# A change to a kernel

A Trainium2 kernel in raw Bass. Each change is traced through the code before it is run; then its result is given, and at the end why.

## The inputs

From the reference program:

~~~python
D_MODEL = 1024
BATCH = 1
SEQ = 256
DEPTH = 2
HEAD_DIM = 64
SB_HEADS = (3 * D_MODEL) // (8 * HEAD_DIM)
FOX_HEADS = (3 * D_MODEL) // (8 * HEAD_DIM)
SB_DIM = SB_HEADS * HEAD_DIM
FOX_DIM = FOX_HEADS * HEAD_DIM
POOL_WINDOWS = (2, 4, 8, 16)
POOL_DIM = D_MODEL // 4
POOL_GROUP = POOL_DIM // len(POOL_WINDOWS)
MIX_DIM = SB_DIM + FOX_DIM + POOL_DIM
SPLIT_POINTS = [SB_DIM, 2 * SB_DIM, 3 * SB_DIM,
                3 * SB_DIM + FOX_DIM, 3 * SB_DIM + 2 * FOX_DIM, 3 * SB_DIM + 3 * FOX_DIM,
                3 * SB_DIM + 3 * FOX_DIM + FOX_HEADS]
C_IN = 3 * SB_DIM + 3 * FOX_DIM + FOX_HEADS + POOL_DIM
Q_BLOCK = 128
MEM_LEN = 256
XA_HEADS = 4
XA_HEAD_DIM = D_MODEL // XA_HEADS
D_FF = ((8 * D_MODEL // 3 + 255) // 256) * 256
N_EXPERTS = 8
TOP_K = 2
MOE_BLOCK = 256
N_DENSE = (DEPTH + 1) // 2
N_MOE = DEPTH // 2
EPS = 1e-6
kernel_name = 'hymba_sb_fox_pool_moe_trunk'
_drawn_inputs = setup_inputs
def setup_inputs(seed: int = 0) -> dict:
    key = jax.random.key(seed)
    ks = jax.random.split(key, 26)
    f32 = jnp.float32
    def nrm(k, shape, fan_in):
        return jax.random.normal(k, shape, f32) * (fan_in ** -0.5)
    def gain(k, shape):
        return 1.0 + 0.05 * jax.random.normal(k, shape, f32)
    return {
        'x': jax.random.normal(ks[0], (BATCH, SEQ, D_MODEL), f32),
        'mem': jax.random.normal(ks[1], (BATCH, MEM_LEN, D_MODEL), f32),
        'mix_norm_pre': gain(ks[2], (DEPTH, D_MODEL)),
        'mix_norm_post': gain(ks[3], (DEPTH, D_MODEL)),
        'w_in': nrm(ks[4], (DEPTH, D_MODEL, C_IN), D_MODEL),
        'b_forget': 2.0 + 0.5 * jax.random.normal(ks[5], (DEPTH, FOX_HEADS), f32),
        'pool_w': nrm(ks[6], (DEPTH, len(POOL_WINDOWS), POOL_GROUP, POOL_GROUP), POOL_GROUP),
        'pool_scale': 1.0 + 0.1 * jax.random.normal(ks[7], (DEPTH, POOL_DIM), f32),
        'w_out': nrm(ks[8], (DEPTH, MIX_DIM, D_MODEL), MIX_DIM),
        'xa_norm_pre': gain(ks[9], (DEPTH, D_MODEL)),
        'xa_norm_post': gain(ks[10], (DEPTH, D_MODEL)),
        'mem_norm': gain(ks[11], (DEPTH, D_MODEL)),
        'xa_wq': nrm(ks[12], (DEPTH, D_MODEL, D_MODEL), D_MODEL),
        'xa_wkv': nrm(ks[13], (DEPTH, D_MODEL, 2 * D_MODEL), D_MODEL),
        'xa_wo': nrm(ks[14], (DEPTH, D_MODEL, D_MODEL), D_MODEL),
        'ffn_norm_pre': gain(ks[15], (DEPTH, D_MODEL)),
        'ffn_norm_post': gain(ks[16], (DEPTH, D_MODEL)),
        'dense_w_gate': nrm(ks[17], (N_DENSE, D_MODEL, D_FF), D_MODEL),
        'dense_w_up': nrm(ks[18], (N_DENSE, D_MODEL, D_FF), D_MODEL),
        'dense_w_down': nrm(ks[19], (N_DENSE, D_FF, D_MODEL), D_FF),
        'router_w': nrm(ks[20], (N_MOE, D_MODEL, N_EXPERTS), D_MODEL),
        'moe_w_gate': nrm(ks[21], (N_MOE, N_EXPERTS, D_MODEL, D_FF), D_MODEL),
        'moe_w_up': nrm(ks[22], (N_MOE, N_EXPERTS, D_MODEL, D_FF), D_MODEL),
        'moe_w_down': nrm(ks[23], (N_MOE, N_EXPERTS, D_FF, D_MODEL), D_FF),
    }
def setup_inputs(seed=0):
    import zlib
    import numpy as np
    out = dict(_drawn_inputs(seed))
    spreads = {}
    factors = {}
    for name, (base, spread) in spreads.items():
        noise = np.random.default_rng([zlib.crc32(name.encode()), seed]).standard_normal(out[name].shape)
        drawn = base * np.exp(spread * noise) if base else spread * noise
        out[name] = __import__('jax').numpy.asarray(drawn.astype(out[name].dtype))
    for name, factor in factors.items():
        out[name] = (out[name] * factor).astype(out[name].dtype)
    return out
~~~

## The kernel

This version passes the check below. Parts that the changes do not touch are left out, as marked.

~~~python
from contextlib import ExitStack, nullcontext
import numpy as np
import concourse.bass as bass
from concourse import mybir
ALU = mybir.AluOpType
ACT = mybir.ActivationFunctionType
AX_X = mybir.AxisListType.X
F32 = mybir.dt.float32
F32R = mybir.dt.float32r
I32 = mybir.dt.int32
U32 = mybir.dt.uint32
P = 128
D = 1024
SEQ = 256
DEPTH = 2
KT = D // P
TT = SEQ // P
HD = 64
HEADS = 6
# ... lines 20 to 27 left out
EXPERTS = 8
# ... lines 29 to 32 left out
BANKS = 8
LOW = -1.0e30
TRI = P + SEQ
# ... lines 36 to 42 left out
HALF_BLOCK = P // 2
# ... lines 44 to 67 left out
C_IDENT, C_TRI, C_NEG, C_ONES = 0, 128, 256, 384
C_STRICT, C_MIN, C_CAUSAL = 640, 1024, 1408
C_IOTA, C_INV, C_EPS, C_TWICE, C_FOLD, C_END = 1792, 2048, 2560, 2561, 2689, 2817
# ... lines 71 to 92 left out
def build(nc, a, out, consts_dram):
    with ExitStack() as ctx:
        def sb(name, shape, dt=F32):
            return ctx.enter_context(nc.sbuf_tensor(name, shape, dt))
        def sem(name):
            return ctx.enter_context(nc.semaphore(name))
        banks = ctx.enter_context(nc.psum_tensor("banks", [P, BANKS, HALF], F32))
# ... lines 100 to 103 left out
        rows = sb("rows", [P, 2, 2 * KT * SEQ], F32R)
        res = sb("res", [P, TT, D])
# ... lines 106 to 111 left out
        count_i = sb("count_i", [P, EXPERTS], I32)
        topi = sb("topi", [P, TT, 8], U32)
        poolw = sb("poolw", [P, DEPTH, 2, P])
        w_forget = sb("w_forget", [P, DEPTH, KT, HEADS])
        with ExitStack() as before_experts:
            xn = before_experts.enter_context(nc.sbuf_tensor("xn", [P, TT, D], F32))
            phase = before_experts.enter_context(nc.sbuf_tensor("phase", [P, 9 * D], F32))
        xn_low = sb("xn_low", [P, TT, D], F32R)
        xn_high = sb("xn_high", [P, TT, D], F32R)
# ... lines 121 to 126 left out
        ones = cst[:, C_ONES:C_ONES + SEQ]
        strict = cst[:, C_STRICT:C_STRICT + TRI]
        low_min = cst[:, C_MIN:C_MIN + TRI]
        causal = cst[:, C_CAUSAL:C_CAUSAL + TRI]
        iota = cst[:, C_IOTA:C_IOTA + SEQ]
# ... lines 132 to 143 left out
        def plain(t):
            return t.bitcast(F32)
# ... lines 146 to 168 left out
        gpre = after_heads[:, 0:D]
# ... lines 170 to 190 left out
        logits = view(small, 32, TT, 8)
        top = view(small, 48, TT, 8)
        topf = view(small, 64, TT, 8)
        first = view(small, 80, TT, 8)
        second = view(small, 96, TT, 8)
        chosen = view(small, 112, TT, 8)
        gate = view(small, 144, TT, 8)
        rank = view(small, 160, TT, 8)
        gap = view(small, 192, TT)
        egap = view(small, 194, TT)
        gate1 = view(small, 196, TT)
        gate2 = view(small, 198, TT)
# ... lines 203 to 205 left out
        up_to_half = view(small, 304, 8)
        past_half = view(small, 312, 8)
# ... lines 208 to 219 left out
        dve_step = sem("dve_step")
        pool_step = sem("pool_step")
        tile_full = sem("tile_full")
# ... lines 223 to 246 left out
        gpre_in, router_ready = sem("gpre_in"), sem("router_ready")
        row_gained, row_high, row_low = sem("row_gained"), sem("row_high"), sem("row_low")
# ... lines 249 to 252 left out
        gap_ready, gap_exp = sem("gap_ready"), sem("gap_exp")
        chosen_ready = sem("chosen_ready")
        rank_full, rank_ready = sem("rank_full"), sem("rank_ready")
        place_ready, place_g_ready = sem("place_ready"), sem("place_g_ready")
        gathered, x_ready = sem("gathered"), sem("x_ready")
        spread_full, spread_ready = sem("spread_full"), sem("spread_ready")
        sum_full, sum_added = sem("sum_full"), sem("sum_added")
# ... lines 260 to 262 left out
        def after(layer, stage):
            return tile(layer, stage, COUNT[stage] - 1) + 1
# ... lines 265 to 276 left out
        def wait_used(eng, layer, c, r):
# ... lines 278 to 283 left out
            if p < PIECES:
                stage, i = PIECE_TILES[p]
                eng.wait_ge(tile_full, tile(layer, stage, i + 1) + 1)
# ... lines 287 to 292 left out
        def split_tile(layer, stage, i):
# ... lines 294 to 298 left out
            for j in range(2):
                d = 2 * i + j
                g = GAIN_OF[stage] + KT * layer + d
                high, low = (mix_high, mix_low) if stage == "xaT" else (x_high, x_low)
# ... lines 303 to 347 left out
        def tokens_of(eng, e):
            return eng.value_load(count_i[0:1, e:e + 1], min_val=0, max_val=SEQ)
        def experts(eng, name, do):
            for e in range(EXPERTS):
                tokens = tokens_of(eng, e)
                eng.br_cond(tokens < HALF_BLOCK + 1, f"{name}_one{e}", f"{name}_more{e}")
                with nc.body(f"{name}_one{e}", valid_engines=[eng.engine]):
                    ahead = do(e, 1)
# ... lines 356 to 375 left out
        def _(sp):
# ... lines 377 to 396 left out
            def columns(c, src):
# ... lines 398 to 469 left out
        def _(pool):
            steps = [0]
            def chain(ins):
                steps[0] += 1
                ins.then_inc(pool_step, 1)
                pool.wait_ge(pool_step, steps[0])
# ... lines 476 to 488 left out
            for layer in range(DEPTH):
                wait_moved(pool, after(layer, "mixT"))
                chain(pool.memset(flat_xn[:, 0:(HEADS + 1) * SEQ], 0.0))
                for h in range(HEADS):
                    chain(pool.tensor_scalar(decay_q[32:32 + HEADS, h, :], ones[32:32 + HEADS, :],
                                             ident[32:32 + HEADS, 32 + h:33 + h], None, ALU.mult))
                pool.memset(decay_k[0:HEADS, :], 1.0).then_inc(decay_set, 1)
                pool.wait_ge(decay_set, layer + 1)
                chain(pool.memset(u_pad[:, :, 0:PAD], 0.0))
                wait_moved(pool, after(layer, "u"))
                for c in range(2):
                    u = u_pad[:, c, :]
                    end = PAD + SEQ
                    def wider(dst, src, shift):
                        lo = 2 * shift - 1
                        chain(pool.tensor_tensor(dst[:, lo:end], src[:, lo:end], src[:, lo - shift:end - shift], ALU.add))
# ... lines 505 to 509 left out
                    for half, src in enumerate((run_a, run_b)):
                        rows = slice(64 * half, 64 * half + 64)
                        chain(pool.tensor_tensor(pool_r[rows, c, :], src[rows, PAD:end], inv_count[rows, c, :], ALU.mult))
                        ins = pool.tensor_tensor(pool_r[rows, c, :], pool_r[rows, c, :], u[rows, PAD:end], ALU.subtract)
                        chain(ins)
                pool.engine_nop().then_inc(pool_ready, 1)
# ... lines 516 to 529 stand in the diff
                    g = gate[:, t, e:e + 1]
                    wide = place_g[:, t, :].rearrange("p (b h s) -> p b h s", b=2, h=2)
                    slots = iota.rearrange("p (b h s) -> p b h s", b=2, h=2)
                    pool.tensor_scalar(wide[:, :, 0, :], slots[:, :, 0, :], rank[:, t, e:e + 1], g, ALU.is_equal, ALU.mult)
                    for b in range(2):
                        ins = pool.tensor_scalar(wide[:, b, 1, :], slots[:, b, 1, :], rank_twice[:, b, t, e:e + 1], g,
                                                 ALU.is_equal, ALU.mult)
                    ins.then_inc(place_g_ready, 1)
            def places(e):
                pool.wait_ge(gathered, KT * e)
                for t in range(TT):
                    pool.tensor_scalar(place[:, t, :], iota, rank[:, t, e:e + 1], chosen[:, t, e:e + 1],
                                       ALU.is_equal, ALU.mult).then_inc(place_ready, 1)
            pool.wait_ge(rank_ready, 2)
            for e in range(EXPERTS):
                gated_places(e)
                if e + 1 < EXPERTS:
                    places(e + 1)
        @block.scalar
        def _(act):
            steps = [0]
            def chain(ins):
                steps[0] += 1
                ins.then_inc(act_step, 1)
                act.wait_ge(act_step, steps[0])
            def move(out_, in_, scale=1.0):
                return act.activation(out_, in_, ACT.Copy, scale=scale)
            def split(layer, c, r=0):
                wait_used(act, layer, c, r)
                act.wait_ge(raw_in[c % RAW], (r + c // RAW + 1) * (16 * PIECE_DMAS))
                move(w_high[:, c % SPLIT, :], raw[:, c % RAW, :]).then_inc(high_ready, 1)
            def rms(n, src, arrived):
                for t in range(TT):
                    arrived(t)
                    act.activation(xn[:, t, :], src[:, t, :], ACT.Square,
# ... lines 565 to 568 left out
                pair = slice(2 * n, 2 * n + 2)
                chain(act.activation(stats[:, 1, pair], stats[:, 0, pair], ACT.Ln, bias=eps, scale=1.0 / D))
                act.activation(stats[:, 2, pair], stats[:, 1, pair], ACT.Exp, scale=-0.5).then_inc(rms_ready, 1)
# ... lines 572 to 577 left out
                rms(norm(layer, 2 * q), h_res, arrived)
            def post(layer, q):
                def arrived(t):
                    if q < 2:
                        wait_moved(act, after(layer, ("out", "xo")[q]))
                    elif layer == 0:
# ... lines 584 to 590 stand in the diff
                if splits(layer, stage):
                    act.wait_ge(tile_full, n + 1)
                    for dst, src, gain, _ in split_tile(layer, stage, i):
                        ins = move(dst, src, gain)
                    ins.then_inc(tile_high, 1)
                elif MOVER[n] == 0:
                    act.wait_ge(tile_full, n + 1)
                    plain_tile(move, layer, stage, i).then_inc(tile_act, 1)
            def memory(layer):
                rms(norm(layer, 0) + 1, mem_n, lambda t: act.wait_ge(mem_in, 16 * (layer + 1)))
            def take_all(layer, stage, start=0, stop=BANKS, last_split=True):
# ... lines 602 to 612 left out
            def heads(layer):
                for i in range(HEADS + 2):
# ... lines 615 to 626 left out
                    if 1 <= i <= HEADS:
                        j, n = i - 1, HEADS * layer + i - 1
                        act.wait_ge(sb_logw, n + 1)
                        act.activation(sb_w[:, j % 2, :], sb_w[:, j % 2, :], ACT.Exp).then_inc(sb_wt, 1)
                        act.wait_ge(fox_turned, n + 1)
                        move(fox_pT[:, j % 2, :], banks[:, 5, 0:TRI]).then_inc(fox_pt, 1)
                    if i >= 2 and i % 2 == 1:
                        pair = (i - 3) // 2
                        act.wait_ge(sb_out, HEADS * layer + 2 * pair + 2)
                        move(mix_high[:, pair, :], banks[:, 7, 0:SEQ]).then_inc(sb_high, 1)
                        act.wait_ge(fox_out, HEADS * layer + 2 * pair + 2)
                        move(mix_high[:, PAIRS + pair, :], banks[:, 6, 0:SEQ]).then_inc(fox_high, 1)
            def xa_heads(layer):
                for i in range(XH + 2):
# ... lines 641 to 650 left out
                    if 1 <= i <= XH:
                        j, n = i - 1, XH * layer + i - 1
                        act.wait_ge(xa_turned, n + 1)
                        move(x_pT[:, j % 2, :], banks[:, 2 + j % 2, :]).then_inc(xa_pt, 1)
# ... lines 655 to 659 left out
            def turned(n, blocks):
                act.wait_ge(hidden_turned, n + 1)
                move(hT_high[:, :, 0:blocks * P], turned_bank[:, :, 0:blocks * P]).then_inc(hT_half, 1)
# ... lines 663 to 675 left out
            def take_output(layer, c, r, y, blocks):
                act.wait_ge(mixed, r * RAW + (c + 1 - before_mixer(layer)))
                move(*halves_of_output(y, blocks)[0]).then_inc(y_act, 1)
# ... lines 679 to 687 left out
            def take_gathered(e, tokens, columns, at):
                def some(groups):
                    for d in columns:
                        act.wait_ge(gathered, KT * e + d + 1)
                        dst = rows[:, e % 2, d * 2 * SEQ:(d + 1) * 2 * SEQ].rearrange("p (s h) -> p h s", h=2)
                        src = banks[:, at(d), :].rearrange("p (h s) -> p h s", h=2)
                        some_slots = slice(0, groups * HALF_BLOCK)
                        move(dst[:, :, some_slots], src[:, :, some_slots]).then_inc(x_ready, 1)
                with act.If(tokens < HALF_BLOCK + 1):
                    some(1)
                with act.Else():
                    some(GROUPS)
            def ahead(c):
                c += SPLIT
                if c < c_moe + MIXER * EXPERTS:
                    wait_mixed(act, c - SPLIT)
                    act.wait_ge(raw_in[c % RAW], (c // RAW + 1) * (16 * PIECE_DMAS))
                    move(w_high[:, c % SPLIT, :], raw[:, c % RAW, :]).then_inc(high_ready, 1)
            def expert(e, groups):
# ... lines 707 to 713 left out
                def take_silu(s):
                    if stacked:
                        act.wait_ge(gate_whole, WIDE_STEPS * e + s + 1)
                    else:
                        wait_mixed(act, piece(e, "gate", s, of_step(s) - 1))
# ... lines 719 to 721 left out
                def take_turned(s):
                    act.wait_ge(hidden_turned, step_at(e, s) + 1)
                    src = turned_of(s, blocks)
                    move(eT_high[:, 0:2 * of_step(s), 0:blocks * P], src).then_inc(hT_half, 1)
# ... lines 726 to 768 left out
                move(*halves_of_output(y_sb, blocks)[0]).then_inc(y_act, 1)
# ... lines 770 to 772 left out
            for layer in range(DEPTH):
# ... lines 774 to 776 left out
                if layer == 0:
                    act.wait_ge(tile_full, 1)
                    move(gcols[:, :], banks[:, 0, 0:G_ROWS]).then_inc(tile_act, 1)
# ... lines 780 to 786 left out
                wait_moved(act, after(layer, "f"))
# ... lines 788 to 807 left out
                take_all(layer, "xo", last_split=False)
                post(layer, 1)
                split_behind(layer, "xo")
                pre(layer, 2)
                take_all(layer, "ffT")
                c = first_piece(layer) + PIECES
# ... lines 814 to 826 stand in the diff
            for t in range(TT):
                act.wait_ge(h_ready, TT * (3 * DEPTH - 1) + t + 1)
                act.dma_start(out[0, t * P:(t + 1) * P, :], h_res[:, t, :]).then_inc(out_done, 16)
            act.wait_ge(out_done, TT * 16)
        @block.vector
        def _(dve):
            steps = [0]
            def chain(ins):
                steps[0] += 1
                ins.then_inc(dve_step, 1)
                dve.wait_ge(dve_step, steps[0])
            def inv_rms(n, t):
                return stats[:, 2, 2 * n + t:2 * n + t + 1]
            def pre(layer, q):
                n = norm(layer, 2 * q)
                dve.wait_ge(rms_ready, n + 1)
                for t in range(TT):
                    dve.tensor_scalar(xn[:, t, :], h_res[:, t, :], inv_rms(n, t), None, ALU.mult).then_inc(xn_ready, 1)
            def post(layer, q):
                n, p = norm(layer, 2 * q + 1), 3 * layer + q
                dve.wait_ge(gpost_in, 16 * (p + 1))
                for t in range(TT):
                    dve.wait_ge(squared, TT * n + t + 1)
                    dve.tensor_tensor(res[:, t, :], res[:, t, :], gpost, ALU.mult).then_inc(gained, 1)
                dve.wait_ge(gained, TT * (p + 1))
                dve.wait_ge(rms_ready, n + 1)
                for t in range(TT):
                    dve.scalar_tensor_tensor(out=h_res[:, t, :], in0=res[:, t, :], scalar=inv_rms(n, t),
                                             in1=h_res[:, t, :], op0=ALU.mult, op1=ALU.add).then_inc(h_ready, 1)
            def move(out_, in_, scale=1.0):
                return dve.tensor_scalar(out_, in_, scale, None, ALU.mult)
            def low(out_, in_, high, gain=None):
                if gain is None:
                    return dve.tensor_tensor(out_, in_, plain(high), ALU.subtract)
                return dve.scalar_tensor_tensor(out=out_, in0=in_, scalar=gain, in1=plain(high), op0=ALU.mult,
                                                op1=ALU.subtract)
            def split(layer, c, r=0):
                dve.wait_ge(high_ready, r * RAW + (c + 1))
                low(w_low[:, c % SPLIT, :], raw[:, c % RAW, :], w_high[:, c % SPLIT, :]).then_inc(low_ready, 1)
            def take(layer, stage, i):
# ... lines 867 to 872 left out
                elif MOVER[n] == 1:
                    dve.wait_ge(tile_full, n + 1)
                    plain_tile(move, layer, stage, i).then_inc(tile_dve, 1)
            def memory(layer):
                n = norm(layer, 0) + 1
                dve.wait_ge(rms_ready, n + 1)
                for t in range(TT):
                    dve.tensor_scalar(mem_n[:, t, :], mem_n[:, t, :], inv_rms(n, t), None, ALU.mult).then_inc(mem_ready, 1)
# ... lines 881 to 892 left out
            def decay(layer):
                fl, fa, fc = (forget[0:HEADS, r, :] for r in range(3))
                wait_moved(dve, after(layer, "f"))
# ... lines 896 to 903 left out
                dve.tensor_scalar(decay_k[32:32 + HEADS, :], fc, -1.0, None, ALU.mult).then_inc(decay_ready, 1)
            def heads(layer):
                for i in range(HEADS + 2):
                    if i < HEADS:
# ... lines 908 to 915 left out
                        dve.tensor_scalar(fox_nmax[:, i % 2, :], fox_max[:, i % 2, :], -1.0, None,
                                          ALU.mult).then_inc(fox_masked, 1)
# ... lines 918 to 920 left out
                        dve.tensor_tensor(sb_keep[:, i % 2, :], sb_keep[:, i % 2, :], strict, ALU.mult).then_inc(sb_kept, 1)
# ... lines 922 to 933 left out
                    if i >= 2 and i % 2 == 1:
                        pair = (i - 3) // 2
                        dve.wait_ge(sb_high, PAIRS * layer + pair + 1)
                        low(mix_low[:, pair, :], banks[:, 7, 0:SEQ], mix_high[:, pair, :]).then_inc(sb_mix, 1)
                        dve.wait_ge(fox_high, PAIRS * layer + pair + 1)
                        low(mix_low[:, PAIRS + pair, :], banks[:, 6, 0:SEQ], mix_high[:, PAIRS + pair, :]).then_inc(fox_mix, 1)
            def xa_heads(layer):
                for i in range(XH + 2):
                    if i < XH:
# ... lines 943 to 946 left out
                        dve.tensor_scalar(x_nmax[:, i % 2, :], x_max[:, i % 2, :], -1.0, None, ALU.mult).then_inc(xa_max, 1)
# ... lines 948 to 960 left out
            def product(c, r, n, blocks):
# ... lines 962 to 964 left out
                dve.tensor_tensor(hidden.rearrange("p b f -> p (b f)")[:, cols],
                                  silu_g.rearrange("p b f -> p (b f)")[:, cols],
                                  banks[:, 5, cols], ALU.mult).then_inc(hidden_ready, 1)
            def turned(n, blocks):
                dve.wait_ge(hT_half, n + 1)
                low(*(t[:, :, 0:blocks * P] for t in (hT_low, turned_bank, hT_high))).then_inc(hT_ready, 1)
# ... lines 971 to 979 left out
            def take_output(layer, c, r, y, blocks):
                dve.wait_ge(mixed, r * RAW + (c + 1 - before_mixer(layer)))
                move(*halves_of_output(y, blocks)[1]).then_inc(y_dve, 1)
            def find_places(e):
                for t in range(TT):
                    dve.tensor_scalar(place[:, t, :], iota, rank[:, t, e:e + 1], chosen[:, t, e:e + 1],
                                      ALU.is_equal, ALU.mult).then_inc(place_ready, 1)
# ... lines 987 to 994 left out
            def ahead(c):
                c += SPLIT
                if c < c_moe + MIXER * EXPERTS:
                    dve.wait_ge(high_ready, c + 1)
                    low(w_low[:, c % SPLIT, :], raw[:, c % RAW, :], w_high[:, c % SPLIT, :]).then_inc(low_ready, 1)
            def add_share(e, i):
# ... lines 1001 to 1007 stand in the diff
                    dve.wait_ge(silu_ready, step_at(e, s) + 1)
                    if stacked:
                        dve.wait_ge(up_whole, WIDE_STEPS * e + s + 1)
                    else:
                        wait_mixed(dve, piece(e, "up", s, of_step(s) - 1))
                    both, at = inner[:, 0:blocks, 0:width(s)], bank_of(1, s, 0, blocks)
                    dve.tensor_tensor(both, both, banks[:, at:at + blocks, 0:width(s)], ALU.mult).then_inc(hidden_ready, 1)
                def take_turned(s):
                    dve.wait_ge(hT_half, step_at(e, s) + 1)
                    src, parts = turned_of(s, blocks), slice(0, 2 * of_step(s))
                    for b in range(blocks):
                        if stacked and b == blocks - 1:
                            second = slice(b * P + HALF_BLOCK, (b + 1) * P)
                            high = eT_high[:, parts, second]
                            ins = low(high, src[:, :, second], high)
                        else:
                            cols = slice(b * P, (b + 1) * P)
                            ins = low(eT_low[:, parts, cols], src[:, :, cols], eT_high[:, parts, cols])
                    ins.then_inc(hT_ready, 1)
                for s in range(WIDE_STEPS):
# ... lines 1028 to 1030 left out
                    if two:
                        ahead(piece(e, "gate", s, 0))
                    if blocks == 1 and s:
                        take_turned(s - 1)
                    ahead(piece(e, "gate", s, of_step(s) - 1))
# ... lines 1036 to 1038 left out
                    if two:
                        ahead(piece(e, "up", s, 0))
                    ahead(piece(e, "up", s, of_step(s) - 1))
# ... lines 1042 to 1045 left out
                    if s:
                        for i in range(2):
                            ahead(piece(e, "down", s - 1, i))
                hint = dve.mark_branch_hint_location() if groups == 1 else None
                take_turned(WIDE_STEPS - 1)
                wait_mixed(dve, piece(e, "down", WIDE_STEPS - 1))
# ... lines 1052 to 1085 stand in the diff
                    for b, shifted in enumerate((up_to_half, past_half)):
# ... lines 1087 to 1092 stand in the diff
                if layer:
                    split(layer - 1, first_piece(layer) - 1 + SPLIT)
                if layer == 0:
                    dve.wait_ge(tile_act, 1)
                take_all(layer, "mixT")
                if layer == 0:
# ... lines 1099 to 1104 left out
                if layer == 0:
                    for k in range(KT):
                        g = G_FF + KT * (DEPTH - 1) + k
                        ins = dve.tensor_scalar(router[:, k, :], router[:, k, :], gcols[:, g:g + 1], None, ALU.mult)
# ... lines 1109 to 1122 left out
                take_all(layer, "xo", last_split=False)
                post(layer, 1)
                pre(layer, 2)
                split_behind(layer, "xo")
                take_all(layer, "ffT")
                c = first_piece(layer) + PIECES
# ... lines 1129 to 1137 stand in the diff
                post(layer, 2)
        @block.tensor
        def _(pe):
            def bank(n):
                if n >= BANKS:
                    m = n - BANKS
                    pe.wait_ge((tile_act, tile_dve)[MOVER[m]], MOVER[:m + 1].count(MOVER[m]))
                return banks[:, n % BANKS, :]
# ... lines 1146 to 1148 left out
            def product(dst, stay, move, start, stop, stacked=False):
                if stacked:
                    pe.matmul(dst, stay[0], move[0], start=start, stop=False, skip_group_check=True)
                    return pe.matmul(dst, stay[0], move[1], start=False, stop=stop, skip_group_check=True)
                pe.matmul(dst, stay[0], move[0], start=start, stop=False, skip_group_check=True)
                pe.matmul(dst, stay[0], move[1], start=False, stop=False, skip_group_check=True)
                return pe.matmul(dst, stay[1], move[0], start=False, stop=stop, skip_group_check=True)
# ... lines 1156 to 1160 left out
            def turn_stage(layer, stage, src, ready, count):
                pe.wait_ge(ready, count)
                for i in range(COUNT[stage]):
# ... lines 1164 to 1168 left out
                    ins.then_inc(tile_full, 1)
            def pieces(layer, stage, tokens=None, x=x_parts):
                for i in range(COUNT[stage]):
# ... lines 1172 to 1183 left out
                    for k in range(KT):
                        if tokens is None:
                            stay, move = parts(wt, every, k, cols), parts(x, every, k, every)
                        else:
                            stay, move = parts(tokens, every, k, cols), parts(wt, every, k, every)
                        ins = product(dst, stay, move, k == 0, k == KT - 1)
                    ins.then_inc(tile_full, 1)
            def heads(layer):
                wait_moved(pe, after(layer, "v"))
                pe.wait_ge(decay_ready, layer + 1)
                for i in range(HEADS + 2):
                    if i < HEADS:
                        rows, c, n = slice(HD * (i % 2), HD * (i % 2) + HD), i // 2, HEADS * layer + i
# ... lines 1197 to 1200 left out
                        for t, cols, keys in ((0, slice(0, P), P), (1, slice(P, TRI), SEQ)):
                            pe.matmul(b[:, cols], fq[:, t * P:(t + 1) * P], fk[:, 0:keys], start=(t == 0), stop=False,
                                      skip_group_check=True)
# ... lines 1204 to 1209 left out
                        pe.matmul(b[:, SEQ:TRI], sk[:, P:SEQ], sq[:, P:SEQ], start=False, stop=False,
                                  skip_group_check=True).then_inc(sb_scored, 1)
                    if 1 <= i <= HEADS:
# ... lines 1213 to 1218 left out
                        pe.matmul(b[:, SEQ:TRI], neg_tri, keep[:, SEQ:TRI], start=False, stop=True,
                                  skip_group_check=True).then_inc(sb_summed, 1)
# ... lines 1221 to 1226 left out
                    if i >= 2:
                        j, n = i - 2, HEADS * layer + i - 2
                        out_rows, pairs = slice(HD * (j % 2), HD * (j % 2) + HD), PAIRS * layer + j // 2
                        for kind, b, wt, ready, moved, done in ((0, 7, sb_w, sb_wt, sb_mix, sb_out),
# ... lines 1231 to 1237 left out
                            pe.matmul(o[:, P:SEQ], v1, wt[:, j % 2, SEQ:TRI], start=False, stop=True,
                                      skip_group_check=True).then_inc(done, 1)
                pe.wait_ge(sb_mix, PAIRS * (layer + 1))
                pe.wait_ge(fox_mix, PAIRS * (layer + 1))
            def xa_heads(layer):
                wait_moved(pe, after(layer, "xq"))
                for i in range(XH + 2):
                    if i < XH:
# ... lines 1246 to 1248 left out
                        for t in range(TT):
                            for k in range(2):
                                ins = pe.matmul(banks[:, i % 2, t * SEQ:(t + 1) * SEQ], xqT[:, 2 * i + k, t * P:(t + 1) * P],
                                                xkT[:, 2 * i + k, :], start=(t == 0 and k == 0), stop=(k == 1),
                                                skip_group_check=True)
# ... lines 1254 to 1280 left out
            def gate_or_up(c, at, half, x=x_parts, turned=None):
                wait_parts(c)
                wt = weights(at, KT, FFC)
                for b in range(TT):
                    for k in range(KT):
                        if turned is not None and b == 0:
                            wait_turned(turned, "ffT", k)
# ... lines 1288 to 1315 left out
            def gather(e, columns, at):
                pe.wait_ge(place_ready, TT * (e + 1))
                for d in columns:
# ... lines 1319 to 1322 left out
                    ins.then_inc(gathered, 1)
            def share(e, halves):
# ... lines 1325 to 1327 left out
                def add(blocks):
# ... lines 1329 to 1338 left out
            def expert(e, groups):
# ... lines 1340 to 1347 left out
                def columns(kind, half, s):
# ... lines 1349 to 1359 left out
                def whole(half, s):
# ... lines 1361 to 1364 left out
                    pe.matmul(banks[:, bank_of(half, s, blocks - 1, blocks), 0:width(s)], fold, low_rows[:, half, 0:width(s)],
                              start=False, stop=True, skip_group_check=True).then_inc(done, 1)
                def turn(s):
                    pe.wait_ge(hidden_ready, step_at(e, s) + 1)
                    dst = turned_of(s, blocks)
                    for b in range(blocks):
                        for j in range(2 * of_step(s)):
                            ins = pe.matmul(dst[:, j, b * P:(b + 1) * P], inner[:, b, j * P:(j + 1) * P],
                                            twice if stacked(b) else ident, start=True, stop=True)
                    ins.then_inc(hidden_turned, 1)
# ... lines 1375 to 1382 stand in the diff
                        wt = weights(c % SPLIT, FPS, D)
                        for b in of:
                            cols = slice(b * P, (b + 1) * P)
                            for hh in range(2):
                                for j in range(FPS):
                                    ins = product(banks[:, 2 * b + hh, :],
                                                  (eT_high[:, 2 * i + j, cols], eT_low[:, 2 * i + j, cols]),
                                                  parts(wt, every, j, slice(hh * HALF, (hh + 1) * HALF)),
# ... lines 1391 to 1400 left out
                def next_rows(pair, at):
                    if e + 1 < EXPERTS:
                        if blocks == 1 and pair[0]:
                            pe.wait_ge(x_ready, KT * (e + 1) + pair[0])
                        gather(e + 1, pair, at)
                pe.wait_ge(x_ready, KT * (e + 1))
                hint = None
                for s in range(WIDE_STEPS):
# ... lines 1409 to 1437 left out
                    if 1 <= s <= 4 and e + 1 < EXPERTS:
                        pe.wait_ge(x_ready, KT * (e + 1) + 2 * s)
# ... lines 1440 to 1449 left out
            pe.transpose(bank(0)[:, 0:G_ROWS], grow[0:G_ROWS, :], ident[0:G_ROWS, 0:G_ROWS]).then_inc(tile_full, 1)
            for layer in range(DEPTH):
# ... lines 1452 to 1460 left out
                ins.then_inc(tile_full, 1)
# ... lines 1462 to 1469 left out
                for c in range(COUNT["pool"]):
                    pe.matmul(bank(tile(layer, "pool", c))[:, 0:SEQ], poolw[:, layer, c, :], pool_r[:, c, :],
                              start=True, stop=True).then_inc(tile_full, 1)
                wait_moved(pe, after(layer, "pool"))
                pieces(layer, "out", mix_parts)
                wait_moved(pe, after(layer, "memT"))
                pieces(layer, "xk")
                pieces(layer, "xv", x_parts)
                wait_moved(pe, after(layer, "xaT"))
# ... lines 1479 to 1481 left out
                turn_stage(layer, "ffT", xn, xn_ready, TT * (3 * layer + 3))
# ... lines 1483 to 1492 left out
                    pe.wait_ge(y_dve, 1)
                    continue
                wait_moved(pe, after(layer, "ffT"))
                pe.wait_ge(router_ready, 1)
                for t in range(TT):
                    for k in range(KT):
# ... lines 1499 to 1511 stand in the diff
                pe.wait_ge(rank_ready, 1)
                gather(0, range(KT), lambda d: d)
                experts(pe, "pe", expert)
                share(EXPERTS - 1, range(4))
_INS = ["x", "mem", "mix_norm_pre", "mix_norm_post", "w_in", "b_forget", "pool_w", "pool_scale", "w_out",
        "xa_norm_pre", "xa_norm_post", "mem_norm", "xa_wq", "xa_wkv", "xa_wo", "ffn_norm_pre", "ffn_norm_post",
# ... lines 1518 to 1534 left out
~~~

## The check

Each version is built for the chip and then run in the instruction-level simulator with its race detector on. The run must end, and the outputs must be finite and agree with the reference within bounds. A version can fail by a data race, a semaphore race, a deadlock, NaN or inf, wrong values, a read of memory that it has not written, or a refusal by the build. The simulator fills memory that was never written with NaN and refuses most reads of bytes that still belong to an earlier tile. The race detector takes semaphore waits and drains, with what follows from them, as order. Queue order serves between TensorE's matmuls and transposes, except in the row-tile case below; on another engine it does not order a compute instruction's write after an earlier compute instruction's read, whatever the distance. It also counts as data races, when nothing orders them, two engines on one PSUM bank and 32-partition quadrant, reads included; two matmuls from different row tiles of one tiling mode into one bank and quadrant; and two Pool instructions in which different Q7 cores both read or both write the same 16 partitions, the cores being counted from each operand's start partition. A wait on an engine's compute instruction covers its earlier compute instructions. Most reads of SBUF or PSUM bytes last written under another tensor's name are refused, padding included.

## Change 1, to the kernel above

~~~diff
--- before.py
+++ after.py
@@ -516,14 +516,6 @@
             last = DEPTH - 1
             pool.wait_ge(xa_mix, XH * DEPTH)
             pool.dma_start(gpre, a["ffn_norm_pre"][last:last + 1, :].to_broadcast([P, D])).then_inc(gpre_in, 16)
-            pool.wait_ge(gpre_in, 16)
-            pool.wait_ge(tile_full, after(last, "ffT"))
-            for t in range(TT):
-                pool.tensor_tensor(xn[:, t, :], xn[:, t, :], gpre, ALU.mult).then_inc(row_gained, 1)
-            for t in range(TT):
-                pool.wait_ge(row_high, t + 1)
-                pool.tensor_tensor(xn_low[:, t, :], xn[:, t, :], plain(xn_high[:, t, :]),
-                                   ALU.subtract).then_inc(row_low, 1)
             def gated_places(e):
                 pool.wait_ge(spread_full, e)
                 for t in range(TT):
@@ -584,7 +576,7 @@
                         act.wait_ge(y_act, 1)
                         act.wait_ge(y_dve, 1)
                     else:
-                        act.wait_ge(sum_added, 1 + 4 * EXPERTS)
+                        act.wait_ge(sum_added, 4 * EXPERTS)
                 rms(norm(layer, 2 * q + 1), res, arrived)
             def take(layer, stage, i):
                 n = tile(layer, stage, i)
@@ -814,13 +806,13 @@
                 if layer == 0:
                     dense(0, c, res)
                 else:
-                    act.wait_ge(gap_ready, 1)
-                    act.activation(egap[:, :], gap[:, :], ACT.Exp).then_inc(gap_exp, 1)
                     for t in range(TT):
                         act.wait_ge(row_gained, t + 1)
                         move(xn_high[:, t, :], xn[:, t, :]).then_inc(row_high, 1)
+                    act.wait_ge(gap_ready, 1)
+                    act.activation(egap[:, :], gap[:, :], ACT.Exp).then_inc(gap_exp, 1)
                     act.wait_ge(rank_ready, 1)
-                    take_gathered(0, tokens_of(act, 0), range(KT), lambda d: d % BANKS)
+                    take_gathered(0, tokens_of(act, 0), (0, 1, 2, 4, 6), lambda d: d)
                     experts(act, "act", expert)
                     act.preload_act_table_set("natural_log_exp_and_others")
                 post(layer, 2)
@@ -1001,7 +993,10 @@
                 t, hh = i // 2, i % 2
                 dve.wait_ge(sum_full, e * 4 + (i + 1))
                 dst = res[:, t, hh * HALF:(hh + 1) * HALF]
-                dve.tensor_tensor(dst, banks[:, i, :], dst, ALU.add).then_inc(sum_added, 1)
+                if e == 0:
+                    move(dst, banks[:, i, :]).then_inc(sum_added, 1)
+                else:
+                    dve.tensor_tensor(dst, banks[:, i, :], dst, ALU.add).then_inc(sum_added, 1)
             def expert(e, groups):
                 blocks, stacked = (groups + 1) // 2, groups % 2
                 def multiply(s):
@@ -1052,34 +1047,49 @@
                 move(*halves_of_output(y_sb, blocks)[1]).then_inc(y_dve, 1)
                 ahead(piece(e, "down", WIDE_STEPS - 1))
                 return hint
+            def route_rows():
+                dve.wait_ge(gpre_in, 16)
+                dve.wait_ge(tile_full, after(DEPTH - 1, "ffT"))
+                for t in range(TT):
+                    dve.tensor_tensor(xn[:, t, :], xn[:, t, :], gpre, ALU.mult).then_inc(row_gained, 1)
+                for t in range(TT):
+                    dve.wait_ge(row_high, t + 1)
+                    low(xn_low[:, t, :], xn[:, t, :], xn_high[:, t, :]).then_inc(row_low, 1)
             def route():
                 dve.wait_ge(logits_full, 1)
                 chain(dve.tensor_copy(logits.rearrange("p a b -> p (a b)"), banks[:, 7, 0:TT * 8]))
                 for t in range(TT):
-                    chain(dve.max(top[:, t, :], logits[:, t, :]))
-                    chain(dve.max_index(topi[:, t, :], top[:, t, :], logits[:, t, :]))
-                    chain(dve.tensor_copy(topf[:, t, :], topi[:, t, :]))
-                    chain(dve.tensor_scalar(first[:, t, :], iota[:, 0:8], topf[:, t, 0:1], None, ALU.is_equal))
-                    chain(dve.tensor_scalar(second[:, t, :], iota[:, 0:8], topf[:, t, 1:2], None, ALU.is_equal))
-                    dve.tensor_tensor(chosen[:, t, :], first[:, t, :], second[:, t, :], ALU.add).then_inc(chosen_ready, 1)
+                    ins = dve.max(top[:, t, :], logits[:, t, :])
+                chain(ins)
+                for t in range(TT):
+                    ins = dve.max_index(topi[:, t, :], top[:, t, :], logits[:, t, :])
+                chain(ins)
+                chain(dve.tensor_copy(topf, topi[:, :, :]))
+                for t in range(TT):
+                    dve.tensor_scalar(first[:, t, :], iota[:, 0:8], topf[:, t, 0:1], None, ALU.is_equal)
+                    ins = dve.tensor_scalar(second[:, t, :], iota[:, 0:8], topf[:, t, 1:2], None, ALU.is_equal)
+                chain(ins)
+                dve.tensor_tensor(chosen, first, second, ALU.add).then_inc(chosen_ready, 1)
                 dve.tensor_tensor(gap[:, :], top[:, :, 1], top[:, :, 0], ALU.subtract).then_inc(gap_ready, 1)
                 dve.wait_ge(gap_exp, 1)
                 chain(dve.tensor_scalar(gate2[:, :], egap[:, :], 1.0, None, ALU.add))
                 chain(dve.reciprocal(gate1[:, :], gate2[:, :]))
                 chain(dve.tensor_tensor(gate2[:, :], egap[:, :], gate1[:, :], ALU.mult))
-                for t in range(TT):
-                    chain(dve.tensor_scalar(gate[:, t, :], first[:, t, :], gate1[:, t:t + 1], None, ALU.mult))
-                    chain(dve.scalar_tensor_tensor(out=gate[:, t, :], in0=second[:, t, :], scalar=gate2[:, t:t + 1],
-                                                   in1=gate[:, t, :], op0=ALU.mult, op1=ALU.add))
                 dve.wait_ge(rank_full, 1)
+                dve.tensor_copy(count_i[:, :], banks[:, 6, TT * 8:TT * 8 + 8]).then_inc(rank_ready, 1)
                 chain(dve.tensor_copy(rank, view(banks[:, 6, :], 0, TT, 8)))
-                counts = banks[:, 6, TT * 8:TT * 8 + 8]
+                find_places(0)
                 counted = logits[:, 0, :]
-                chain(dve.tensor_copy(counted, counts))
-                dve.tensor_copy(count_i[:, :], counted).then_inc(rank_ready, 1)
-                find_places(0)
-                chain(dve.tensor_scalar(up_to_half, counted, HALF_BLOCK + 0.5, None, ALU.is_lt))
-                chain(dve.tensor_scalar(past_half, counted, P + 0.5, None, ALU.is_gt))
+                chain(dve.tensor_copy(counted, count_i[:, :]))
+                for t in range(TT):
+                    ins = dve.tensor_scalar(gate[:, t, :], first[:, t, :], gate1[:, t:t + 1], None, ALU.mult)
+                chain(ins)
+                for t in range(TT):
+                    ins = dve.scalar_tensor_tensor(out=gate[:, t, :], in0=second[:, t, :], scalar=gate2[:, t:t + 1],
+                                                   in1=gate[:, t, :], op0=ALU.mult, op1=ALU.add)
+                chain(ins)
+                dve.tensor_scalar(up_to_half, counted, HALF_BLOCK + 0.5, None, ALU.is_lt)
+                dve.tensor_scalar(past_half, counted, P + 0.5, None, ALU.is_gt)
                 chain(dve.tensor_scalar(half_more, counted, P + HALF_BLOCK + 0.5, None, ALU.is_lt))
                 chain(dve.tensor_tensor(past_half, past_half, half_more, ALU.mult))
                 for t in range(TT):
@@ -1087,6 +1097,11 @@
                         ins = dve.scalar_tensor_tensor(out=rank_twice[:, b, t, :], in0=shifted, scalar=float(HALF_BLOCK),
                                                        in1=rank[:, t, :], op0=ALU.mult, op1=ALU.add)
                 ins.then_inc(rank_ready, 1)
+            def take_gathered(columns):
+                for d in columns:
+                    dve.wait_ge(gathered, d + 1)
+                    dst = rows[:, 0, d * 2 * SEQ:(d + 1) * 2 * SEQ].rearrange("p (s h) -> p h s", h=2)
+                    move(dst, banks[:, d, :].rearrange("p (h s) -> p h s", h=2)).then_inc(x_ready, 1)
             dve.wait_ge(consts_in, 16)
             for layer in range(DEPTH):
                 pre(layer, 0)
@@ -1129,9 +1144,9 @@
                 if layer == 0:
                     dense(0, c, res)
                 else:
+                    route_rows()
                     route()
-                    dve.memset(res[:, :, :], 0.0).then_inc(sum_added, 1)
-                    dve.wait_ge(sum_added, 1)
+                    take_gathered((3, 5, 7))
                     experts(dve, "dve", expert)
                     for i in range(4):
                         add_share(EXPERTS - 1, i)
@@ -1375,8 +1390,8 @@
                 def outputs(s, of=None):
                     of = range(blocks) if of is None else of
                     pe.wait_ge(hT_ready, step_at(e, s) + 1)
-                    if s == 0:
-                        pe.wait_ge(sum_added, 4 * e + 1)
+                    if e and s == 0:
+                        pe.wait_ge(sum_added, 4 * e)
                     for i in range(of_step(s)):
                         c = piece(e, "down", s, i)
                         wait_parts(c)
@@ -1499,13 +1514,13 @@
                         ins = pe.matmul(banks[:, 7, t * 8:t * 8 + 8], xT[:, k, t * P:(t + 1) * P], router[:, k, :],
                                         start=(k == 0), stop=(k == KT - 1))
                 ins.then_inc(logits_full, 1)
-                pe.wait_ge(chosen_ready, TT)
-                before, all_rows = strict[:, 0:P], ones[:, 0:P]
-                for at, terms in ((0, ((before, 0),)), (8, ((all_rows, 0), (before, 1))),
-                                  (16, ((all_rows, 0), (all_rows, 1)))):
-                    for m, (mask, t) in enumerate(terms):
-                        ins = pe.matmul(banks[:, 6, at:at + 8], mask, chosen[:, t, :],
-                                        start=(m == 0), stop=(m == len(terms) - 1))
+                pe.wait_ge(chosen_ready, 1)
+                ahead, every_row = strict[:, 0:P], ones[:, 0:P]
+                for at, mask, which in ((0, ahead, slice(0, TT)), (8, every_row, slice(0, 1)),
+                                        (16, every_row, slice(0, 1)), (16, every_row, slice(1, TT))):
+                    ins = pe.matmul(banks[:, 6, at:at + 8 * (which.stop - which.start)], mask,
+                                    chosen[:, which, :].rearrange("p t e -> p (t e)"), start=(at == 0),
+                                    stop=(which.stop == TT and at > 0), skip_group_check=True)
                 ins.then_inc(rank_full, 1)
                 pe.wait_ge(row_high, TT)
                 pe.wait_ge(row_low, TT)
~~~

### Trace

1. Hunks in order.
- Pool: the waits on `gpre_in` and `tile_full`, the gain of `xn` and the `xn_low` subtraction go.
- ACT `post`: `sum_added` threshold 33 becomes 32.
- ACT layer 1: the row moves go ahead of the `gap` Exp; gathered columns 0,1,2,4,6.
- DVE `add_share`: expert 0 copies instead of adding.
- DVE `route_rows` is new; `route` is regrouped; `rank_ready` 1 now comes from the `count_i` copy.
- DVE `take_gathered` is new: columns 3,5,7 into `rows[:, 0]`.
- DVE: the memset of `res` goes.
- PE `outputs`: the wait is 4e, none for e=0.
- PE ranks: four matmuls in bank 6, `chosen_ready` 1.

2. Who orders the gain on DVE? `dve.wait_ge(tile_full, after(DEPTH - 1, "ffT"))` covers the PE transposes that read `xn`. They waited on `xn_ready`, so DVE's earlier write is covered too. `gpre_in` 16 covers the DMA, which Pool issues after `xa_mix`. `gpre` is the same slice as before. Closed.

3. Does `low(xn_low[t], xn[t], xn_high[t])` read finished bytes? `row_high` t+1 follows ACT's move, which waited on `row_gained` t+1, so both DVE's gain and ACT's read of `xn[t]` are complete. `xn_low` and `xn_high` are allocated after `before_experts` closes, so they may lie over `xn` and `phase`. If `xn_low` lies at the start of `xn`, row t is an elementwise operation in place, and ACT's read is covered. ACT writes `xn_high[0]` after `row_gained` 1 while row 1 still reads `gpre`. The addresses of `gpre` are in lines left out. The relative order of those two accesses is unchanged by the move from Pool to DVE, so no new overlap arises.

4. Can the new order deadlock? DVE gains both rows; ACT moves them, raising `row_high` to 2; DVE subtracts and waits for `logits_full`. PE reaches the logits with `ffT` moved and `router_ready`, and needs no row semaphore there. DVE then raises `chosen_ready` and `gap_ready`; ACT, past its rows, raises `gap_exp`. PE gives `rank_full`. No cycle.

5. Route head. The two `max` instructions write disjoint 8-column parts; `chain(ins)` on the second covers both. The same holds for `max_index`, and `topf` is copied after that chain. `first` and `second` for both t are covered before `dve.tensor_tensor(chosen, first, second, ALU.add)`. One increment of `chosen_ready` meets PE's wait of 1. `chosen` occupies columns 112 to 127 of `small`, contiguous, so the merge to 16 columns is legal.

6. Rank matmuls. The first, start=True, writes columns 0:16 with `ahead` times both chosen tiles. It clears the whole bank's bits on its quadrants, then sets 0:16. The second adds ones times chosen 0 on 8:16, where bits are set: the right rank for t=1. The third, start=False at 16:24, finds bits clear and overwrites; the fourth adds. The Trainium skill's PSUM page states this zero-region and overwrite behaviour. Only the last has stop=True; that page gives `last_mm` no effect, and every one has `skip_group_check=True`. The values equal the old ones.

7. Is bank 6 overwritten before `rank` is read? DVE now runs `tensor_copy(count_i, ...).then_inc(rank_ready, 1)` first and copies `rank` from bank 6 afterwards. PE passes `rank_ready` 1 perhaps during that second copy, and `gather` will write bank 6. But `gather(0, ...)` begins with `pe.wait_ge(place_ready, TT * (e + 1))` = 2, and `find_places(0)` follows the chained rank copy. PE therefore touches no bank until DVE's read is complete. The suspicion closes on the `place_ready` wait.

8. Count reads. ACT and PE load `count_i` after `rank_ready` 1, the increment attached to its writer. DVE's own load and `counted` copy come after the rank chain, which covers the earlier copy. `counted` overwrites `logits[:, 0, :]`, whose `max` and `max_index` readers were chained. FP32 to int32 and back is exact for counts up to 256.

9. Gates and `rank_twice`. `gate1` and `gate2` are chained before use. The `gate` products for both t are chained before the in-place second pass. `up_to_half` and `past_half` are unchained, but the `half_more` chain comes later on the same engine and covers both before the product and `rank_twice`. Pool's `rank_ready` 2 comes only after `rank_twice`, so Pool sees gate, rank, chosen and the doubled ranks. It also covers DVE's reads of `gpre` and `xn`, should `place_g` lie over them.

10. Gathered columns. ACT takes 0,1,2,4,6 (5 increments) and DVE 3,5,7 (3), total 8 = KT. PE's first wait is `x_ready` 8, which needs every one, so no increment can stand in for another. Expert 1's increments need `gathered` above 8, issued only after that wait; printed later thresholds are 8 plus something. Each reader waits for `gathered` d+1 and reads bank d, while PE has moved to later banks; ACT and DVE never share a bank. Column 7 waits for 8 and writes 3584:4096 of a 4096-wide row. DVE copies all 256 slots even where ACT copies 64. The inside of `gather` is left out, but it takes no token count and ACT's `some(GROUPS)` path reads the same full bank, so it is taken as written in full. `rows` is F32R and DVE writes F32R elsewhere; PSUM input with SBUF output is legal.

11. Is `rows[:, 0]` later rewritten safely? ACT's write for expert 2 waits for `gathered` counts PE issues after `x_ready` 8, which covers DVE.

12. Sums. `add_share(0, i)` for i=0..3 writes all four 512-column parts of `res`, so no part keeps the old value. The write follows earlier reads of `res`: post(1, 1) ends in `h_ready`, which ACT waits on before the next rms, and DVE waits on `rms_ready` in `pre`. Expert 1 reads `res` after `sum_full`; PE's `outputs` in expert 1 waited for `sum_added` 4, and its share comes later, so the read-after-write is ordered. Totals: 8 × 4 = 32, matching ACT.

13. Removing the e=0 wait on PE: it guarded only the memset. Banks 0 to 3 last held gathered columns; `x_ready` 8 covers them. The waits inside `share` are left out; the printed ones on `sum_added` agree.

14. New names on PE: `ahead` and `every_row`. No printed PE code calls a function `ahead`; those belong to the ACT and DVE blocks. Closed as far as printed.

15. Weighing: no fault was met. The riskiest access is the late DVE copy of `rank` from bank 6 after `rank_ready` 1, and `pe.wait_ge(place_ready, TT * (e + 1))` closes it. Next is the shared `x_ready`, closed by the full count of 8. What remains is risk in unseen lines of `gather`, `share` and the aliases. The forecast is a pass.

Verdict before the run: it passes the check (chance of passing: 88 in 100).

### Result

The version passed the check. It also gave the right result on a Trainium2 chip.

## Why change 1 passed

A near version failed with a data race:

~~~text
PsumBankConflict: PSUM bank conflict (core 0): PE WRITE(banks) and the earlier DVE READ(banks) both use PSUM bank 6, partitions 0-31, and nothing orders them: the earlier instruction is DVE instruction #523 and engine PE is only synchronized with DVE instructions through #522.
Prior Instruction I-9372 : DVE TensorCopy out=[dt.float32@small_set+32:[[328, 128], [1, 8]]] in=[dt.float32@banks_set+3088:[[4096, 128], [1, 8]]]  update:S[dve_step]++1
[cut]
~~~

From that version to this one:

~~~diff
--- before.py
+++ after.py
@@ -1081,5 +1081,5 @@
                 find_places(0)
                 counted = logits[:, 0, :]
-                chain(dve.tensor_copy(counted, banks[:, 6, TT * 8:TT * 8 + 8]))
+                chain(dve.tensor_copy(counted, count_i[:, :]))
                 for t in range(TT):
                     ins = dve.tensor_scalar(gate[:, t, :], first[:, t, :], gate1[:, t:t + 1], None, ALU.mult)
~~~

The tightest spot is the end of the life of PSUM bank 6 as the rank bank. PE fills it, DVE reads counts and ranks from it, and then `gather(0, range(KT), lambda d: d)` writes column 6 into the same bank. What releases PE is `pe.wait_ge(place_ready, TT * (e + 1))`, which `find_places(0)` meets. So every DVE read of bank 6 must precede `find_places(0)`. Here both do: the copy into `count_i`, then the chained copy into `rank`. The later read is `chain(dve.tensor_copy(counted, count_i[:, :]))`, from SBUF.

The near version read `banks[:, 6, TT * 8:TT * 8 + 8]` at that point, after `find_places(0)`. Its message names a DVE TensorCopy reading `banks_set+3088`, which is 6 × 512 + 16, the count columns, into `small_set+32`, the `logits` view. PE was synchronized only through #522, one instruction before #523; #522 is likely the second `place_ready` instruction. PE's write is likely the gather of column 6. The chain after the copy held back DVE, not PE.

The message and the check give the rule: two engines on one bank and quadrant need an order, reads included. The PSUM page says such overlap raises a hardware error.

The trace in hindsight. The forecast was right. Step 7 decided it: it named bank 6 against `gather` and closed it with the `place_ready` wait. Step 8 placed the `counted` copy after the rank chain but did not say that its source is now SBUF, the point on which the near version failed. One inexact line, step 1: "`rank_ready` 1 now comes from the `count_i` copy". It already did; what changed is that this copy reads bank 6 directly. The recounted numbers hold: 5 + 3 = 8, 8 × 4 = 32, and 3584 to 4096. Steps 3, 10 and 13 leaned on left-out lines (`gpre` and aliases, the inside of `gather`, `share`); the pass settles those doubts for this run's inputs.

To carry over. When reads of a PSUM bank are reordered around the semaphore increment that lets TensorE reuse the bank, check that every remaining read of it, small copies included, comes before and is covered by that increment; a chain placed after it orders only the reading engine.
